# A change to a kernel

A Trainium2 kernel in raw Bass for eight cores. Each change is traced through the code before it is run; then its result is given, and at the end why.

## The inputs

From the reference program:

~~~python
D_MODEL = 1024
BATCH = 8
SEQ = 2048
DEPTH = 2
GRID_W = 64
CTX_LEN = 256
RET_HEADS = 4
RET_DIM = 64
RET_W = RET_HEADS * RET_DIM
RET_CHUNK = 128
MLA_HEADS = 8
MLA_NOPE = 64
MLA_ROPE = 32
MLA_V = 64
MLA_Q_RANK = 256
MLA_KV_RANK = 128
MLA_W = MLA_HEADS * MLA_V
POOL_GROUPS = 4
POOL_WINDOWS = (2, 4, 8, 16)
POOL_W = D_MODEL - RET_W - MLA_W
POOL_GDIM = POOL_W // POOL_GROUPS
MIX_W = RET_W + MLA_W + POOL_W
IN_SIZES = (RET_W, RET_W, RET_W, RET_W, MLA_Q_RANK, MLA_KV_RANK, MLA_ROPE, POOL_W)
IN_W = sum(IN_SIZES)
D_FF = 4 * D_MODEL
Q_BLOCK = 128
ROPE_BASE = 10000.0
EPS = 1e-6
def setup_inputs(seed: int = 0) -> dict:
    key = jax.random.key(seed)
    ks = jax.random.split(key, 20)
    f32 = jnp.float32
    def nrm(k, shape, fan_in):
        return jax.random.normal(k, shape, f32) * (fan_in ** -0.5)
    def gain(k, shape):
        return 1.0 + 0.02 * jax.random.normal(k, shape, f32)
    base = 1.0 - 2.0 ** (-5.0 - jnp.arange(RET_HEADS, dtype=f32))
    logit = jnp.log(base) - jnp.log1p(-base)
    ret_decay_logit = jnp.broadcast_to(logit, (DEPTH, 2, RET_HEADS)) + 0.1 * jax.random.normal(ks[12], (DEPTH, 2, RET_HEADS), f32)
    return {
        "x": jax.random.normal(ks[0], (BATCH, SEQ, D_MODEL), f32),
        "c": jax.random.normal(ks[1], (BATCH, D_MODEL), f32),
        "ctx": jax.random.normal(ks[2], (BATCH, CTX_LEN, D_MODEL), f32),
        "c_ctx": jax.random.normal(ks[3], (D_MODEL,), f32),
        "w_ada": nrm(ks[4], (DEPTH, D_MODEL, 6 * D_MODEL), D_MODEL),
        "b_ada": 0.01 * jax.random.normal(ks[5], (DEPTH, 6 * D_MODEL), f32),
        "norm_mix": gain(ks[6], (DEPTH, D_MODEL)),
        "w_in": nrm(ks[7], (DEPTH, D_MODEL, IN_W), D_MODEL),
        "q_norm": gain(ks[8], (DEPTH, MLA_Q_RANK)),
        "w_uq": nrm(ks[9], (DEPTH, MLA_Q_RANK, MLA_HEADS * (MLA_NOPE + MLA_ROPE)), MLA_Q_RANK),
        "kv_norm": gain(ks[10], (DEPTH, MLA_KV_RANK)),
        "w_ukv": nrm(ks[11], (DEPTH, MLA_KV_RANK, MLA_HEADS * (MLA_NOPE + MLA_V)), MLA_KV_RANK),
        "ret_decay_logit": ret_decay_logit,
        "w_pool": nrm(ks[13], (DEPTH, POOL_GROUPS, POOL_GDIM, POOL_GDIM), POOL_GDIM),
        "pool_scale": 1.0 + 0.1 * jax.random.normal(ks[14], (DEPTH, POOL_W), f32),
        "w_out": nrm(ks[15], (DEPTH, MIX_W, D_MODEL), MIX_W),
        "norm_mlp": gain(ks[16], (DEPTH, D_MODEL)),
        "w_ff1": nrm(ks[17], (DEPTH, D_MODEL, D_FF), D_MODEL),
        "w_ff2": nrm(ks[18], (DEPTH, D_FF, D_MODEL), D_FF),
        "norm_final": gain(ks[19], (D_MODEL,)),
    }
~~~

## The kernel

This version passes the check below. Parts that the changes do not touch are left out, as marked.

~~~python
import numpy as np
from contextlib import ExitStack
import concourse.bass as bass
import concourse.mybir as mybir
from concourse.bass_utils import run_bass_kernel_spmd
F32 = mybir.dt.float32
BF16 = mybir.dt.bfloat16
ALU = mybir.AluOpType
AF = mybir.ActivationFunctionType
AX = mybir.AxisListType
D = 1024
T = 2304
NT = 18
BLK = [(0, 256), (256, 512), (768, 512), (1280, 512), (1792, 512)]
EPS = 1e-6
SCALE_MLA = 96.0 ** -0.5
B_ORDER = [1, 0] + list(range(17, 1, -1))
# ... lines 18 to 21 left out
    def at(self, *key):
        return (self.sem, 0) if Sig.counting else (self.sem, self.n[key])
    def tick(self, *key):
        if Sig.counting:
            assert key not in self.n, key
            self.total += self.step
            self.n[key] = self.total
        else:
            self.told += self.step
            assert self.n[key] == self.told, (key, self.n[key], self.told)
        return self.sem, self.step
class Counting:
    def wait_ge(self, *a, **k):
        return self
# ... lines 36 to 55 left out
def qblocks(l):
    return [0, 1, 2, 3, 4] if l == 0 else [1, 2, 3, 4]
# ... lines 58 to 62 left out
    order = qorder(l)
# ... lines 64 to 69 left out
    for qi, bi in enumerate(order):
# ... lines 71 to 88 left out
def build_nc():
# ... lines 90 to 112 left out
    def bank(b, p0, p1, c0, c1):
        if b < 4:
            o = 512 * (b % 2)
            return ps2[b // 2][p0:p1, o + c0:o + c1]
        if b < 7:
            return ps1[b - 4][p0:p1, c0:c1]
        return psT32[p0:p1, c0:c1]
# ... lines 120 to 122 left out
    H = ar.alloc("H", [128, 8, T], BF16)
# ... lines 124 to 138 left out
    A12 = [ar.alloc("A1", [128, 2, 8, 2], F32), ar.alloc("A2", [128, 2, 8, 2], F32)]
    AF_ = ar.alloc("AFin", [128, 8], F32)
    lg = ar.alloc("lg", [128, 2, 2, 4], F32)
    lg2 = ar.alloc("lg2", [128, 2, 2, 2], F32)
    ones2 = ar.alloc("ones2", [128, 128], BF16)
    small = ar.alloc("small", [128, 64], F32)
    epsb = ar.alloc("epsb", [128, 4], F32)
    base = ar.off
    def own(name, shape, dt, off):
        return ar.alloc(name, shape, dt, off=base + off)
    WqA = own("WqA", [128, 8, 512], BF16, 0)
# ... lines 150 to 152 left out
    kr = own("kr", [128, 2, T], BF16, 16384)
    vbt = own("vbt", [128, NT, 256], BF16, 25600)
    Sbf = own("Sbf", [128, NT, 2, 2, 64], BF16, 34816)
    t1f = [own("t1f", [128, 512], F32, 44032 + 2048 * i) for i in range(2)]
    t2f = [own("t2f", [128, 512], F32, 48128 + 2048 * i) for i in range(2)]
# ... lines 158 to 160 left out
    Sf = [own("Sf", [128, 2, 64], F32, 52480 + 512 * i) for i in range(4)]
    Wv = own("Wv", [128, 8, 256], BF16, 54528)
    SD = [own("SD", [128, 2, 2, 2, 128], BF16, 54528 + 2048 * i) for i in range(2)]
    rope = [own("rope", [128, 2, 512], F32, 58624 + 4096 * i) for i in range(2)]
    kt = own("kt", [128, 4, 256], BF16, 66816)
    vw = [own("vw", [128, 512], BF16, 68864 + 1024 * i) for i in range(4)]
    mconst = own("mconst", [128, 4, 128], F32, 72960)
    efree = own("efree", [128, 2, 128], F32, 75008)
    mtmp = own("mtmp", [128, 2, 128], F32, 76032)
    WkA = own("WkA", [128, 8, 512], BF16, 79872)
    Ust = own("Ust", [128, NT, 2, 64], F32, 88064)
    Wvf = own("Wvf", [128, 8, 256], F32, 88064)
    qr = [own("qr", [128, 2, 512], BF16, 66816 + 2048 * i) for i in range(2)]
    qd = [own("qd", [128, 2, 512], BF16, 70912 + 2048 * i) for i in range(2)]
    sqr = own("sqr", [128, 2, 512], BF16, 75008)
    gs = own("gs", [128, 2, 512], F32, 77056)
    l1 = own("l1", [128, 2, 512], F32, 81152)
# ... lines 178 to 184 stand in the diff
    Wu = own("Wu", [128, 8, 256], BF16, 0)
    Wout_p = own("Wout_p", [128, 2, 1024], BF16, 4096)
# ... lines 187 to 213 left out
    vaug = ar.alloc("vaug", [128, NT, 4, 192], BF16)
    qTh = [ar.alloc("qTh", [128, 512], BF16) for _ in range(QRING)]
    PT = [ar.alloc("PT", [128, 1024], BF16) for _ in range(3)]
    mixm = [ar.alloc("mixm", [128, 4, 512], BF16) for _ in range(2)]
# ... lines 218 to 224 stand in the diff
    wada1 = own("wada", [128, 8, 1024], BF16, 79872)
    ost = [own("ost", [128, 512], F32, 79872 + 2048 * i) for i in range(4)]
    stack = ExitStack()
    def sig(name, step=1):
        return Sig(stack.enter_context(nc.semaphore(name)), step)
    x_in = [sig("x_in%d" % b, 16) for b in range(5)]
    const_in = sig("const_in", 16)
    wada_in = [sig("wada_in%d" % i, 16) for i in range(2)]
    wk_in, wq_in, wg_in, woutr_in = sig("wk_in", 16), sig("wq_in", 16), sig("wg_in", 16), sig("woutr_in", 16)
# ... lines 234 to 236 left out
    ang_in = [sig("angles_in%d" % i, 16) for i in range(2)]
    wuq_in, wukv_in, woutm_in = sig("wuq_in", 16), sig("wukv_in", 16), sig("woutm_in", 16)
    w1_in = [sig("w1_in%d" % i, 16) for i in range(3)]
    w2_in = [sig("w2_in%d" % i, 16) for i in range(3)]
    out_done = [sig("out_done%d" % i, 16) for i in range(4)]
    consts_set = sig("consts_set")
# ... lines 243 to 249 stand in the diff
    pl_pe, pl_act, pl_dve = sig("pool_pe"), sig("pool_act"), sig("pool_dve")
    mp_pe, mp_act, mp_dve = sig("mlaproj_pe"), sig("mlaproj_act"), sig("mlaproj_dve")
    kv_pe, kv_act, kv_dve = sig("kv_pe"), sig("kv_act"), sig("kv_dve")
    s_done, p_done, pv_done, side_pe = sig("s_done"), sig("p_done"), sig("pv_done"), sig("side_pe")
    at_dve, ones_set = sig("att_dve"), sig("ones_set")
# ... lines 255 to 257 left out
    ost_done = sig("ost_done")
# ... lines 259 to 266 left out
    def mod(l, vi, c, w):
        return modT[:, l, vi * 8 + c, w:w + 1]
    def xblk(c, bi):
        t0, n = BLK[bi]
        return X[:, c, t0:t0 + n]
# ... lines 272 to 276 left out
        sp.dma_start(out=cst[:, :], in_=cst_d).then_inc(*const_in.tick())
# ... lines 278 to 281 left out
        sp.dma_start(out=Wvf[:, :, :], in_=w_in_d[l].rearrange("(k p) n -> p k n", p=128)[:, :, 512:768]
                     ).then_inc(*wvf_in.tick(l))
    def sp_x(sp, bi):
        t0, n = BLK[bi]
        sp.dma_start(out=X[:, :, t0:t0 + n], in_=xT_d.rearrange("(c p) t -> p c t", p=128)[:, :, t0:t0 + n]
                     ).then_inc(*x_in[bi].tick())
# ... lines 288 to 370 left out
    def tiles_of(bi):
        return [0, 1] if bi == 0 else list(range(4 * bi - 2, 4 * bi + 2))
    def outs(l):
        return [4, 3, 2, 1] + ([0] if l == 0 else [])
# ... lines 375 to 377 left out
    def pool_wk(pool, l):
        wv = w_in_d[l].rearrange("(k p) n -> p k n", p=128)
        if l:
            pool.wait_ge(*ada_mm.at(1, 5))
        pool.dma_start(out=WkA[:, :, 0:256], in_=wv[:, :, 256:512]).then_inc(*wk_in.tick(l, 0))
        pool.dma_start(out=WkA[:, :, 256:512], in_=wv[:, :, 1984:2240]).then_inc(*wk_in.tick(l, 1))
    def pool_wq(pool, l):
        wv = w_in_d[l].rearrange("(k p) n -> p k n", p=128)
        if l:
            pool.wait_ge(*ff2_done.at(0, 6, 4, 7))
        else:
            pool.wait_ge(*h_done.at(0, 0, 4, 7))
        pool.dma_start(out=WqA[:, :, 0:256], in_=wv[:, :, 0:256]).then_inc(*wq_in.tick(l, 0))
# ... lines 391 to 401 stand in the diff
        what, bi = RT_USES[i]
# ... lines 403 to 411 stand in the diff
        sp.dma_start(out=rope[r][:, :, :], in_=ropeR_d.rearrange("p (a t) -> p a t", a=2)[:, :, (bi - 1) * 512:bi * 512]
                     ).then_inc(*rope_in[r].tick(l, what, bi))
# ... lines 414 to 427 left out
        sp.dma_start(out=mconst[:, :, :], in_=mconst_d.rearrange("p (a i) -> p a i", a=4)).then_inc(*rtab_in.tick(l, 0))
        sp.dma_start(out=efree[:, :, :], in_=efree_d.rearrange("p (a i) -> p a i", a=2)).then_inc(*rtab_in.tick(l, 1))
# ... lines 430 to 477 left out
        ts = tiles_of(bi) if bi < 5 else []
        return [ts[0:2], ts[2:4]]
    def pe_states(pe, l):
# ... lines 481 to 520 left out
        for bi in range(5):
# ... lines 522 to 524 left out
                keys(bi + 1)
            if l == 0 and bi < 3:
# ... lines 527 to 533 stand in the diff
                for p in range(2):
# ... lines 535 to 540 stand in the diff
                if half == 0:
                    pe.wait_ge(*k_act.at(l, "kt", bi))
                sums(bi, half)
    def act_states(act, l):
        def values(bi, half):
            if pairs_of(bi)[half]:
                tb = pairs_of(bi)[half][1]
                act.wait_ge(*k_pe.at(l, "v", tb))
                act.activation(out=vbt[:, tb - 1:tb + 1, :],
                               in_=bank(4 + half, 0, 128, 0, 512).rearrange("p (a e) -> p a e", a=2),
                               func=AF.Copy).then_inc(*k_act.tick(l, "v", tb))
# ... lines 552 to 559 left out
        for bi in range(5):
# ... lines 561 to 572 left out
            for half in range(2):
                if bi < 4:
                    values(bi + 1, half)
                if pairs_of(bi)[half]:
# ... lines 577 to 579 left out
                    act.activation(out=Ust[:, tb - 1:tb + 1, :, :], in_=u5[:, :, :, 1, :],
                                   func=AF.Copy).then_inc(*k_act.tick(l, "ub", tb))
# ... lines 582 to 607 stand in the diff
            for p in range(2):
                dve.wait_ge(*k_pe.at(l, "k", bi, p))
                dve_rope(dve, k_dve, l, "k", bi, p, 2 * p, kr[:, p, t0:t0 + n], "kr")
        def values(bi, half):
            for j, tb in enumerate(pairs_of(bi)[half]):
                dve.wait_ge(*k_act.at(l, "v", tb + 1 - j))
# ... lines 614 to 616 left out
                dve.tensor_tensor(out=vw[tb % 4][:, :].rearrange("p (h d e) -> p h d e", h=4, d=2),
                                  in0=bc(pv, 2, [128, 4, 2, 64]), in1=bc(wk2[:, :, :], 3, [128, 4, 2, 64]),
                                  op=ALU.mult).then_inc(*k_dve.tick(l, "vw", tb))
# ... lines 620 to 627 left out
        for bi in range(5):
# ... lines 629 to 635 left out
            for half in range(2):
                for j, tb in enumerate(pairs_of(bi)[half]):
                    if j == 0:
                        dve.wait_ge(*k_act.at(l, "ub", tb + 1))
                    if tb >= 4:
                        dve.wait_ge(*sf_copied.at(l, tb - 4))
                    for p in range(2):
                        c0 = j * 256 + p * 128
                        u = bank(6, 0, 128, c0, c0 + 64)
                        if tb == 0:
                            dve.tensor_copy(out=Sf[0][:, p, :], in_=u).then_inc(*k_dve.tick(l, "sf", tb, p))
                            continue
                        dve.wait_ge(*k_dve.at(l, "sf", tb - 1, p))
                        dve.scalar_tensor_tensor(out=Sf[tb % 4][:, p, :], in0=Sf[(tb - 1) % 4][:, p, :],
                                                 scalar=G2[:, 0, p:p + 1], in1=u, op0=ALU.mult,
# ... lines 651 to 659 stand in the diff
                dve.scalar_tensor_tensor(out=Ust[:, tb, p, :], in0=Ust[:, s, p, :], scalar=G2[:, 1, p:p + 1],
                                         in1=Ust[:, tb, p, :], op0=ALU.mult,
# ... lines 662 to 708 stand in the diff
                        q0, c0 = (h % 2) * 64, (2 * c + h // 2) * 128
                        ins = pe.matmul(bank(sb[h % 2], 0, 128, c0, c0 + 128),
                                        kr[q0:q0 + 64, h // 2, tb * 128:(tb + 1) * 128],
# ... lines 712 to 741 stand in the diff
                    inter = [(d_, s) for d_, s in ((0, tb - 1 if tb else None), (1, slot_b(tb))) if s is not None]
                    for d_, s in inter:
                        ins = pe.matmul(bank(2 + p, q0, q0 + 64, c * 128, c * 128 + 128), Sbf[q0:q0 + 64, s, d_, p, :],
# ... lines 745 to 756 stand in the diff
    def pair(b, n):
        return ps2[b // 2][:, :].rearrange("p (a i) -> p a i", a=2)[:, :, 0:n]
    def act_outs(act, l):
        order = outs(l)
        def gate(i):
            bi = order[i]
            n = BLK[bi][1]
# ... lines 764 to 770 stand in the diff
        for i, bi in enumerate(order):
# ... lines 772 to 785 stand in the diff
        for i in range(4, len(upairs(l))):
# ... lines 787 to 806 stand in the diff
                                            in0=qr[i % 2][:, p, 0:nt * 128].rearrange("p (c i) -> p c i", c=nt),
                                            in1=bc(tabQ[:, d_, p, :], 1, [128, nt, 128]), op=ALU.mult)
            ins.then_inc(*o_dve.tick(l, "qb", bi))
        def gate(i):
            bi = order[i]
            n = BLK[bi][1]
            dve.wait_ge(*o_act.at(l, "l2", bi))
            dve.scalar_tensor_tensor(out=both(l2, n), in0=both(l2, n), scalar=0.5, in1=both(l1, n), op0=ALU.mult,
                                     op1=ALU.add).then_inc(*o_dve.tick(l, "cm", bi))
        def finish(i):
            bi = order[i]
            n = BLK[bi][1]
            dve.wait_ge(*o_act.at(l, "r", bi))
# ... lines 820 to 832 stand in the diff
                    dve.wait_ge(*o_pe.at(l, "o", order[i - 1]))
                for par in range(2):
                    dve.tensor_tensor(out=SD[g][:, par, :, :, :],
# ... lines 836 to 867 stand in the diff
                       ).then_inc(*woutp_in.tick(l))
        pool.wait_ge(*o_pe.at(l, "g", last))
# ... lines 870 to 874 left out
        tb = upairs(l)[i]
# ... lines 876 to 882 left out
    def act_u(act, l, i):
        tb = upairs(l)[i]
        act.wait_ge(*pl_pe.at(l, "u", i))
        act.activation(out=utok[:, tb:tb + 2, :], in_=bank(4 + i % 4, 0, 128, 0, 512).rearrange("p (a e) -> p a e", a=2),
                       func=AF.Copy).then_inc(*pl_act.tick(l, "u", i))
    def pe_pool(pe, l):
        order = qblocks(l)
        nu = len(upairs(l))
        def fold(half):
            for p in range(2):
                for par in range(2):
                    b = 2 * p + par
# ... lines 895 to 903 stand in the diff
        def pooled(i):
            bi = order[i]
            for p in range(2):
# ... lines 907 to 911 left out
                for j, tb in enumerate(tiles_of(bi)):
                    first, last = tb in (0, 2), tb in (1, NT - 1)
# ... lines 914 to 958 left out
        order = qblocks(l)
        for i, bi in enumerate(order):
# ... lines 961 to 971 left out
    def dve_pool(dve, l):
        for half in range(2):
            for p in range(2):
                for par in range(2):
                    b = 2 * p + par
                    dve.wait_ge(*pl_pe.at(l, "fold", half, b))
                    dve.tensor_copy(out=Wc[64 * par:64 * par + 64, p, half * 512:half * 512 + 512],
                                    in_=bank(b, 64 * par, 64 * par + 64, 0, 512)).then_inc(*pl_dve.tick(l, "fold", half, b))
# ... lines 980 to 982 left out
        for bi in qblocks(l):
# ... lines 984 to 986 left out
        if l == 0:
# ... lines 988 to 994 stand in the diff
                       ).then_inc(*wm2_in.tick(l))
    ANGLES = [("p", bi) for bi in range(1, 5)] + [("q", bi) for bi in range(1, 5)]
    def sp_angles(sp, l, what, bi):
        i = ANGLES.index((what, bi))
        if i >= 2:
            was, b0 = ANGLES[i - 2]
            sp.wait_ge(*(mp_dve.at(l, b0, "r2") if was == "p" else at_dve.at(l, "r1", b0, 1)))
        sp.dma_start(out=rq[i % 2][:, :, :], in_=ropeM_d.rearrange("p (a t) -> p a t", a=2)[:, :, (bi - 1) * 512:bi * 512]
                     ).then_inc(*ang_in[i % 2].tick(l, what, bi))
# ... lines 1004 to 1007 left out
        for bi in range(1, 5):
# ... lines 1009 to 1012 left out
        for bi in range(5):
# ... lines 1014 to 1048 left out
        for bi in range(5):
# ... lines 1050 to 1068 left out
        for bi in range(5):
# ... lines 1070 to 1115 left out
        old = qorder(l)[i // 8]
# ... lines 1117 to 1122 left out
        for bi in qorder(l):
# ... lines 1124 to 1145 left out
        for i, (what, j, bi) in enumerate(KV):
# ... lines 1147 to 1158 left out
        for i, (what, j, bi) in enumerate(KV):
# ... lines 1160 to 1171 left out
        for i, (what, j, bi) in enumerate(KV):
# ... lines 1173 to 1199 left out
        order = qorder(l)
# ... lines 1201 to 1292 left out
    def dve_att(dve, l):
        dve_kv(dve, l)
        order = qorder(l)
# ... lines 1296 to 1298 left out
        for st in att_steps(l):
# ... lines 1300 to 1322 left out
            elif st[0] == "qn":
                bi, j = st[1:]
                n = BLK[bi][1]
                b, _ = side.take("qn", bi, j)
# ... lines 1327 to 1332 left out
            elif st[0] == "fin":
# ... lines 1334 to 1338 left out
                dve.reciprocal(out=rden[o0:o0 + 64, 0:n],
                               in_=bank(4 + h % 2, d0, d0 + 64, 0, n)).then_inc(*at_dve.tick(l, "rden", bi, h))
                dve.wait_ge(*at_dve.at(l, "rden", bi, h))
                if qi >= 2 and h == 0:
                    dve.wait_ge(*side_pe.at(l, "w", order[qi - 2], 7))
                dve.tensor_tensor(out=mixm[qi % 2][o0:o0 + 64, h // 2, 0:n], in0=bank(4 + h % 2, o0, o0 + 64, 0, n),
                                  in1=rden[o0:o0 + 64, 0:n], op=ALU.mult).then_inc(*at_dve.tick(l, "mix", bi, h))
            elif st[0] == "w":
                bi, oc = st[1:]
                if bi != order[-1]:
                    b, _ = side.take("x", bi, oc)
# ... lines 1350 to 1355 stand in the diff
    def mlp_jobs(l):
        return [(g, bi) for g in range(8) for bi in qblocks(l)]
# ... lines 1358 to 1360 left out
    def norm_prev(key, back=1):
        i = norm_seq().index(key)
        return norm_seq()[i - back] if i >= back else None
    def ahead(l, k):
        return (l, 1, qblocks(l)[k]) if k < len(qblocks(l)) else None
# ... lines 1366 to 1368 left out
    def pool_mlp(pool, l):
        last = qorder(l)[-1]
        for g in range(8):
            s = g % 3
            if g == 0:
# ... lines 1374 to 1379 stand in the diff
            pool.dma_start(out=W1[s][:, :, :],
                           in_=w_ff1_d[l].rearrange("(k p) n -> p k n", p=128)[:, :, g * 512:(g + 1) * 512]
                           ).then_inc(*w1_in[s].tick(l, g))
            pool.dma_start(out=W2[s][:, :, :],
                           in_=w_ff2_d[l, g * 512:(g + 1) * 512, :].rearrange("(k p) n -> p k n", p=128)
# ... lines 1385 to 1390 stand in the diff
        for k in range(len(jobs) + 1):
            if k < len(jobs):
# ... lines 1393 to 1400 left out
    def norm_bufs(key):
        i = norm_seq().index(key) % 2
        if key[:2] == (0, 0):
            return n_sq, n_rs[i], n_tf, 7
        return m_sq, m_rs[i], m_tf, 0 if key in (ahead(0, 0), ahead(1, 0)) else 7
    def pe_norm_block(pe, key):
        n = BLK[key[2]][1]
        sq, _, _, b = norm_bufs(key)
# ... lines 1409 to 1414 left out
    def act_norm_squares(act, key):
        l, p, bi = key
        t0, n = BLK[bi]
        if norm_prev(key):
            act.wait_ge(*ss_done.at(*norm_prev(key)))
        if p == 1:
            act.wait_ge(*at_dve.at(l, "x", bi, 7))
# ... lines 1422 to 1425 left out
        act.activation(out=norm_bufs(key)[0][:, :, 0:n], in_=X[:, :, t0:t0 + n], func=AF.Square).then_inc(*sq_done.tick(*key))
    def act_norm_root(act, key):
        l, p, bi = key
        n = BLK[bi][1]
# ... lines 1430 to 1450 stand in the diff
        _, rs, tf, _ = norm_bufs(key)
        dve.wait_ge(*rs_done.at(*key))
# ... lines 1453 to 1459 stand in the diff
                    dve.wait_ge(*out_done[c % 4].at(*was))
# ... lines 1461 to 1473 stand in the diff
        u = 0
        last = qorder(l)[-1]
        for k in range(len(jobs) + 2):
            if k < len(jobs):
# ... lines 1478 to 1483 left out
                if g == 0:
                    pe.wait_ge(*h_done.at(l, 1, bi, 7))
# ... lines 1486 to 1569 left out
    def sp_final(sp):
        bs = qblocks(1)
# ... lines 1572 to 1578 stand in the diff
            sp.wait_ge(*out_done[i].at(bs[-1], 4 + i))
    def pe_program(pe):
# ... lines 1581 to 1618 left out
    def pool_program(pool):
# ... lines 1620 to 1623 left out
        for l in range(2):
# ... lines 1625 to 1635 left out
                pool_ada(pool, 0, 5)
# ... lines 1637 to 1645 stand in the diff
            sp_ret(sp, l)
# ... lines 1647 to 1755 left out
~~~

## The check

Each version is built for the chip and then run in the instruction-level simulator with its race detector on. The run must end, and the outputs must be finite and agree with the reference within bounds. A version can fail by a data race, a semaphore race, a deadlock, NaN or inf, wrong values, a read of memory that it has not written, or a refusal by the build. The simulator fills memory that was never written with NaN and refuses most reads of bytes that still belong to an earlier tile.

## Change 1, to the kernel above

~~~diff
--- before.py
+++ after.py
@@ -178,7 +178,7 @@
     l2 = own("l2", [128, 2, 512], F32, 85248)
     mixr = own("mixr", [128, 2, T], BF16, 89344)
     n_sq = own("sq", [128, 8, 512], BF16, 0)
-    n_tf = [own("tmpf", [128, 512], F32, 8192 + 2048 * i) for i in range(2)]
+    n_tf = [own("tmpf", [128, 512], F32, 8192 + 2048 * i) for i in range(3)]
     n_rs = [own("rs", [128, 512], F32, (77056, 14336)[i]) for i in range(2)]
     wada0 = [own("wada", [128, 8, 1024], BF16, 16384 + 16384 * i) for i in range(2)]
     wadaP = own("wada", [128, 8, 1024], BF16, 67584)
@@ -218,7 +218,7 @@
     W1 = [own("W1", [128, 8, 512], BF16, (0, 34816, 51200)[i]) for i in range(3)]
     W2 = [own("W2", [128, 4, 1024], BF16, (8192, 43008, 59392)[i]) for i in range(3)]
     m_sq = own("sq", [128, 8, 512], BF16, 18432)
-    m_tf = [own("tmpf", [128, 512], F32, 26624 + 2048 * i) for i in range(2)]
+    m_tf = [own("tmpf", [128, 512], F32, (26624, 28672, 16384)[i]) for i in range(3)]
     m_rs = [own("rs", [128, 512], F32, 30720 + 2048 * i) for i in range(2)]
     rl = [own("rl", [128, 512], F32, 67584 + 2048 * i) for i in range(2)]
     h1 = [own("h1", [128, 4, 512], BF16, 71680 + 4096 * i) for i in range(2)]
@@ -243,7 +243,7 @@
     small_act, small_dve = sig("small_act"), sig("small_dve")
     ada_mm, mod_set, a_set = sig("ada_mm"), sig("mod_set"), sig("a_set")
     sq_done, ss_done, ln_done, rs_done = sig("sq_done"), sig("ss_done"), sig("ln_done"), sig("rs_done")
-    tf_done, h_done = sig("tf_done"), sig("h_done")
+    tf_done, h_done = {0: sig("tf_done_dve"), 1: sig("tf_done_pool")}, sig("h_done")
     rt_act, rt_dve = sig("rettab_act"), sig("rettab_dve")
     k_pe, k_act, k_dve, sf_copied = sig("states_pe"), sig("states_act"), sig("states_dve"), sig("states_copied")
     o_pe, o_act, o_dve = sig("retout_pe"), sig("retout_act"), sig("retout_dve")
@@ -391,11 +391,17 @@
         pool.dma_start(out=WqA[:, :, 256:512], in_=wv[:, :, 1728:1984]).then_inc(*wq_in.tick(l, 1))
         pool.dma_start(out=Wg[:, :, :], in_=wv[:, :, 768:1024]).then_inc(*wg_in.tick(l))
     def pool_ret(pool, l):
-        for tb in range(NT):
-            if tb == 6 and l == 0:
+        if l == 0:
+            pool_norm_block(pool, (0, 0, 0))
+            pool_norm_block(pool, (0, 0, 1))
+        for bi in range(5):
+            if l == 0 and bi < 3:
+                pool_norm_block(pool, (0, 0, bi + 2))
+            for tb in tiles_of(bi):
+                pool.wait_ge(*k_dve.at(l, "sf", tb, 1))
+                pool.tensor_copy(out=Sbf[:, tb, 0, :, :], in_=Sf[tb % 4][:, :, :]).then_inc(*sf_copied.tick(l, tb))
+            if l == 0 and bi == 2:
                 pool_wq(pool, l)
-            pool.wait_ge(*k_dve.at(l, "sf", tb, 1))
-            pool.tensor_copy(out=Sbf[:, tb, 0, :, :], in_=Sf[tb % 4][:, :, :]).then_inc(*sf_copied.tick(l, tb))
     RT_USES = [("k", 1), ("k", 2), ("k", 3), ("k", 4), ("q", 2), ("q", 1)]
     RT_BUF = [0, 1, 0, 1, 1, 0]
     def sp_rope(sp, l, i):
@@ -403,9 +409,9 @@
         if i == 2 or i == 3:
             sp.wait_ge(*k_dve.at(l, "t", i - 1, 1))
         elif i == 4:
-            sp.wait_ge(*o_dve.at(l, "t", 4, 1))
+            sp.wait_ge(*o_dve.at(l, "t", 4, 0))
         elif i == 5:
-            sp.wait_ge(*o_dve.at(l, "t", 3, 1))
+            sp.wait_ge(*o_dve.at(l, "t", 3, 0))
         elif l:
             sp.wait_ge(*ff2_done.at(0, 5, 4, 7))
         r = RT_BUF[i]
@@ -527,7 +533,7 @@
                 pe.wait_ge(*ln_done.at(0, 0, bi + 2))
             elif l and bi == 0:
                 pe.wait_ge(*ln_done.at(1, 0, 4))
-            pe.wait_ge(*(k_dve.at(l, "kr", bi) if bi else k_dve.at(l, "t", 0, 1)))
+            pe.wait_ge(*(k_dve.at(l, "kr", bi, 1) if bi else k_dve.at(l, "t", 0, 1)))
             if bi:
                 pe.wait_ge(*k_act.at(l, "kt", bi - 1))
             for j, tb in enumerate(tiles_of(bi)):
@@ -535,6 +541,9 @@
                     ins = pe.transpose(psT[:, j * 256 + p * 128:j * 256 + p * 128 + 128],
                                        kr[:, p, tb * 128:(tb + 1) * 128], ident[:, :])
             ins.then_inc(*k_pe.tick(l, "tr", bi))
+            if bi == 4:
+                pe.wait_ge(*wq_in.at(l, 1))
+                pe_queries(pe, l, 0, 0)
             for half in range(2):
                 if bi < 4:
                     values(bi + 1, half)
@@ -582,26 +591,26 @@
                 if l == 0 and bi < 2 and half == 0:
                     act_norm_squares(act, (0, 0, bi + 3))
         act_ret_decays(act, l)
-        for bi in (0, 4, 3, 2, 1):
-            ts = tiles_of(bi)
-            act.wait_ge(*k_dve.at(l, "sb", ts[0], 1))
-            act.activation(out=Sbf[:, ts[0]:ts[-1] + 1, 1, :, :], in_=Ust[:, ts[0]:ts[-1] + 1, :, :],
-                           func=AF.Copy).then_inc(*k_act.tick(l, "sb", bi))
+        act_back(act, l, 0)
+        act_back(act, l, 4)
+    def act_back(act, l, bi):
+        ts = tiles_of(bi)
+        act.wait_ge(*k_dve.at(l, "sb", ts[0], 1))
+        act.activation(out=Sbf[:, ts[0]:ts[-1] + 1, 1, :, :], in_=Ust[:, ts[0]:ts[-1] + 1, :, :],
+                       func=AF.Copy).then_inc(*k_act.tick(l, "sb", bi))
     def dve_rope(dve, sg, l, what, bi, p, ba, out, key):
         n = BLK[bi][1]
         if bi == 0:
             dve.tensor_copy(out=out, in_=bank(ba, 0, 128, 0, n)).then_inc(*sg.tick(l, "t", bi, p))
         else:
             tab, there = rope_tab(l, what, bi)
-            if p == 0:
-                dve.wait_ge(*there)
+            dve.wait_ge(*there)
             dve.tensor_tensor(out=t1f[p][:, :], in0=bank(ba, 0, 128, 0, n), in1=tab[:, 0, :], op=ALU.mult)
             dve.tensor_tensor(out=t2f[p][:, :], in0=bank(ba + 1, 0, 128, 0, n), in1=tab[:, 1, :],
                               op=ALU.mult).then_inc(*sg.tick(l, "t", bi, p))
             dve.wait_ge(*sg.at(l, "t", bi, p))
-            ins = dve.tensor_tensor(out=out, in0=t1f[p][:, :], in1=t2f[p][:, :], op=ALU.add)
-            if p == 1:
-                ins.then_inc(*sg.tick(l, key, bi))
+            dve.tensor_tensor(out=out, in0=t1f[p][:, :], in1=t2f[p][:, :],
+                              op=ALU.add).then_inc(*sg.tick(l, key, bi, p))
     def dve_states(dve, l):
         def keys(bi):
             t0, n = BLK[bi]
@@ -651,9 +660,11 @@
                                                  op1=ALU.add).then_inc(*k_dve.tick(l, "sf", tb, p))
                 if bi < 4:
                     values(bi + 1, half)
-    def dve_scan_back(dve, l):
-        for tb in B_ORDER[1:]:
+    def dve_scan_back(dve, l, bi):
+        for tb in reversed(tiles_of(bi)):
             s = slot_b(tb)
+            if s is None:
+                continue
             for p in range(2):
                 if s != B_ORDER[0]:
                     dve.wait_ge(*k_dve.at(l, "sb", s, p))
@@ -662,47 +673,43 @@
                                          op1=ALU.add).then_inc(*k_dve.tick(l, "sb", tb, p))
     QB = ((0, 1), (6, 7))
     SB0, SB1 = (4, 5), (2, 3)
+    def pe_queries(pe, l, i, p):
+        bi = outs(l)[i]
+        t0, n = BLK[bi]
+        if i == 0 and p == 0:
+            pe.wait_ge(*k_dve.at(l, "t", 4, 0))
+        elif i == 0:
+            pe.wait_ge(*k_dve.at(l, "sf", NT - 1, 1))
+            pe.wait_ge(*k_act.at(l, "kt", 4))
+        elif p == 0:
+            pe.wait_ge(*o_dve.at(l, "gs", outs(l)[i - 1]))
+        else:
+            pe.wait_ge(*o_dve.at(l, "t", outs(l)[i - 1], 1))
+        for s in range(2 if bi else 1):
+            for k in range(8):
+                ins = pe.matmul(bank(QB[p][s], 0, 128, 0, n), WqA[:, k, s * 256 + p * 128:s * 256 + p * 128 + 128],
+                                H[:, k, t0:t0 + n], start=k == 0, stop=k == 7)
+        ins.then_inc(*o_pe.tick(l, "q", bi, p))
     def pe_outs(pe, l):
         order = outs(l)
-        free = {b: k_act.at(l, "kt", 4) for b in (7,)}
-        free[6] = k_dve.at(l, "sf", NT - 1, 1)
-        for b in (0, 1):
-            free[b] = k_dve.at(l, "t", 4, 0)
-        for b in (2, 3):
-            free[b] = k_dve.at(l, "t", 4, 1)
-        for b in (4, 5):
-            free[b] = k_dve.at(l, "vw", NT - 1)
-        def queries(i):
+        def squares(i):
             bi = order[i]
-            t0, n = BLK[bi]
-            for p in range(2):
-                for s in range(2 if bi else 1):
-                    b = QB[p][s]
-                    pe.wait_ge(*free[b])
-                    free[b] = o_dve.at(l, "t", bi, p)
-                    for k in range(8):
-                        ins = pe.matmul(bank(b, 0, 128, 0, n), WqA[:, k, s * 256 + p * 128:s * 256 + p * 128 + 128],
-                                        H[:, k, t0:t0 + n], start=k == 0, stop=k == 7)
-                ins.then_inc(*o_pe.tick(l, "q", bi, p))
-        def squares(bi):
             n = BLK[bi][1]
             pe.wait_ge(*o_act.at(l, "sq", bi))
+            pe.wait_ge(*o_dve.at(l, "o", bi))
             for p in range(2):
-                pe.wait_ge(*free[p])
-                free[p] = o_act.at(l, "l2", bi)
-                ins = pe.matmul(bank(p, 0, 128, 0, n), ones2[:, :], sqr[:, p, 0:n], start=True, stop=True)
+                ins = pe.matmul(bank(2 + p, 0, 128, 0, n), ones2[:, :], sqr[:, p, 0:n], start=True, stop=True)
             ins.then_inc(*o_pe.tick(l, "ss", bi))
-        pe.wait_ge(*wq_in.at(l, 1))
-        pe.wait_ge(*wg_in.at(l))
-        queries(0)
-        for i, bi in enumerate(order):
-            t0, n = BLK[bi]
-            pe.wait_ge(*o_dve.at(l, "qr" if bi else "t", bi, *(() if bi else (1,))))
+        def scores(i):
+            bi = order[i]
+            for p in range(2):
+                pe.wait_ge(*(o_dve.at(l, "qr", bi, p) if bi else o_dve.at(l, "t", bi, p)))
             for g in range(len(tiles_of(bi)) // 2):
                 sb = (SB0, SB1)[g]
-                for par in range(2):
-                    pe.wait_ge(*free[sb[par]])
-                    free[sb[par]] = o_dve.at(l, "SD", bi, g, par)
+                if g == 0:
+                    pe.wait_ge(*(o_dve.at(l, "SD", order[i - 1], 0, 1) if i else k_dve.at(l, "vw", NT - 1)))
+                else:
+                    pe.wait_ge(*(o_act.at(l, "l2", order[i - 1]) if i else k_dve.at(l, "t", 4, 1)))
                 for c in range(2):
                     tb = tiles_of(bi)[2 * g + c]
                     for h in range(4):
@@ -712,30 +719,28 @@
                                         qr[i % 2][q0:q0 + 64, h // 2, (2 * g + c) * 128:(2 * g + c + 1) * 128],
                                         start=True, stop=True)
                 ins.then_inc(*o_pe.tick(l, "s", bi, g))
-            if i:
-                squares(order[i - 1])
+        def gate(i):
+            bi = order[i]
+            t0, n = BLK[bi]
+            pe.wait_ge(*o_dve.at(l, "t", bi, 0))
             for p in range(2):
-                pe.wait_ge(*free[p])
-                free[p] = o_dve.at(l, "gs", bi)
                 for k in range(8):
                     ins = pe.matmul(bank(p, 0, 128, 0, n), Wg[:, k, p * 128:(p + 1) * 128], H[:, k, t0:t0 + n],
                                     start=k == 0, stop=k == 7)
             ins.then_inc(*o_pe.tick(l, "g", bi))
-            if i + 1 < len(order):
-                queries(i + 1)
-            pe.wait_ge(*o_dve.at(l, "qb", bi))
-            pe.wait_ge(*k_act.at(l, "sb", 1))
-            pe.wait_ge(*sf_copied.at(l, NT - 1))
-            for b in (2, 3):
-                pe.wait_ge(*free[b])
-                free[b] = o_dve.at(l, "o", bi)
+        def products(i):
+            bi = order[i]
+            pe.wait_ge(*o_dve.at(l, "SD", bi, len(tiles_of(bi)) // 2 - 1, 1))
+            if i:
+                pe.wait_ge(*o_act.at(l, "l2", order[i - 1]))
             for c, tb in enumerate(tiles_of(bi)):
-                if c % 2 == 0:
-                    pe.wait_ge(*o_dve.at(l, "SD", bi, c // 2, 1))
                 for h in range(4):
                     q0, p = (h % 2) * 64, h // 2
                     pe.matmul(bank(2 + p, q0, q0 + 64, c * 128, c * 128 + 128), vbt[:, tb, h * 64:(h + 1) * 64],
                               SD[c // 2][:, h % 2, c % 2, p, :], start=c == 0, stop=False)
+            pe.wait_ge(*o_dve.at(l, "qb", bi))
+            pe.wait_ge(*k_act.at(l, "sb", bi))
+            pe.wait_ge(*sf_copied.at(l, NT - 1))
             for c, tb in enumerate(tiles_of(bi)):
                 for h in range(4):
                     q0, p = (h % 2) * 64, h // 2
@@ -745,12 +750,26 @@
                                         qd[d_][q0:q0 + 64, p, c * 128:(c + 1) * 128],
                                         start=False, stop=d_ == inter[-1][0] and tb == tiles_of(bi)[-1])
             ins.then_inc(*o_pe.tick(l, "o", bi))
+        pe_queries(pe, l, 0, 1)
+        pe.wait_ge(*wg_in.at(l))
+        for i in range(len(order)):
+            if i:
+                squares(i - 1)
+            if i + 1 < len(order):
+                pe_queries(pe, l, i + 1, 1)
+            scores(i)
+            gate(i)
+            products(i)
+            if i + 1 < len(order):
+                pe_queries(pe, l, i + 1, 0)
         pe.wait_ge(*wu_in.at(l))
         for i in range(len(upairs(l))):
             if i == 4:
-                squares(order[-1])
-            if i < 4:
-                pe.wait_ge(*free[4 + i])
+                squares(len(order) - 1)
+            if i in (0, 1):
+                pe.wait_ge(*o_dve.at(l, "SD", order[-1], 0, i))
+            elif i in (2, 3):
+                pe.wait_ge(*o_dve.at(l, "t", order[-1], 1))
             pe_u(pe, l, i)
     def both(t, n):
         return t[:, :, 0:n]
@@ -764,7 +783,7 @@
             act.wait_ge(*o_pe.at(l, "ss", bi))
             if i:
                 act.wait_ge(*o_dve.at(l, "y", order[i - 1]))
-            act.activation(out=both(l2, n), in_=pair(0, n), func=AF.Ln, bias=epsb[:, 1:2],
+            act.activation(out=both(l2, n), in_=pair(2, n), func=AF.Ln, bias=epsb[:, 1:2],
                            scale=1.0 / 64.0).then_inc(*o_act.tick(l, "l2", bi))
             act.wait_ge(*o_dve.at(l, "cm", bi))
             act.activation(out=both(l2, n), in_=both(l2, n), func=AF.Exp, scale=-1.0).then_inc(*o_act.tick(l, "r", bi))
@@ -772,14 +791,16 @@
             n = BLK[bi][1]
             if i:
                 gate(i - 1)
+            act.wait_ge(*o_pe.at(l, "o", bi))
+            if i:
+                act.wait_ge(*o_pe.at(l, "ss", order[i - 1]))
+            act.activation(out=both(sqr, n), in_=pair(2, n), func=AF.Square).then_inc(*o_act.tick(l, "sq", bi))
             act.wait_ge(*o_dve.at(l, "gs", bi))
             act.activation(out=both(l1, n), in_=both(gs, n), func=AF.Exp, scale=-1.0).then_inc(*o_act.tick(l, "e", bi))
             act.wait_ge(*o_act.at(l, "e", bi))
             act.activation(out=both(l1, n), in_=both(l1, n), func=AF.Ln, bias=epsb[:, 2:3]).then_inc(*o_act.tick(l, "l1", bi))
-            act.wait_ge(*o_pe.at(l, "o", bi))
-            if i:
-                act.wait_ge(*o_pe.at(l, "ss", order[i - 1]))
-            act.activation(out=both(sqr, n), in_=pair(2, n), func=AF.Square).then_inc(*o_act.tick(l, "sq", bi))
+            if i + 1 < len(order) and order[i + 1]:
+                act_back(act, l, order[i + 1])
         for i in range(4):
             act_u(act, l, i)
         gate(len(order) - 1)
@@ -787,20 +808,20 @@
             act_u(act, l, i)
     def dve_outs(dve, l):
         order = outs(l)
-        def queries(i):
+        def queries(i, p):
             bi = order[i]
             n = BLK[bi][1]
-            for p in range(2):
-                dve.wait_ge(*o_pe.at(l, "q", bi, p))
-                if i >= 2 and p == 0:
-                    dve.wait_ge(*o_pe.at(l, "s", order[i - 2], len(tiles_of(order[i - 2])) // 2 - 1))
-                dve_rope(dve, o_dve, l, "q", bi, p, QB[p][0], qr[i % 2][:, p, 0:n], "qr")
+            dve.wait_ge(*o_pe.at(l, "q", bi, p))
+            if i >= 2:
+                dve.wait_ge(*o_pe.at(l, "s", order[i - 2], len(tiles_of(order[i - 2])) // 2 - 1))
+            dve_rope(dve, o_dve, l, "q", bi, p, QB[p][0], qr[i % 2][:, p, 0:n], "qr")
         def decays(i):
             bi = order[i]
             nt = len(tiles_of(bi))
             if i:
                 dve.wait_ge(*o_pe.at(l, "o", order[i - 1]))
-            dve.wait_ge(*(o_dve.at(l, "qr", bi) if bi else o_dve.at(l, "t", bi, 1)))
+            for p in range(2):
+                dve.wait_ge(*(o_dve.at(l, "qr", bi, p) if bi else o_dve.at(l, "t", bi, p)))
             for d_ in range(2):
                 for p in range(2):
                     ins = dve.tensor_tensor(out=qd[d_][:, p, 0:nt * 128].rearrange("p (c i) -> p c i", c=nt),
@@ -820,13 +841,17 @@
             t0 = BLK[bi][0]
             dve.tensor_tensor(out=mixr[:, :, t0:t0 + n], in0=both(gs, n), in1=both(l2, n),
                               op=ALU.mult).then_inc(*o_dve.tick(l, "y", bi))
-        queries(0)
+        queries(0, 0)
+        dve.wait_ge(*k_act.at(l, "ub", NT - 1))
+        dve_scan_back(dve, l, 0)
+        dve_scan_back(dve, l, 4)
+        queries(0, 1)
         dve.wait_ge(*rt_act.at(l, "tq"))
-        decays(0)
-        dve_scan_back(dve, l)
-        dve.wait_ge(*k_act.at(l, "sb", 1))
         for i, bi in enumerate(order):
             n = BLK[bi][1]
+            if i:
+                queries(i, 0)
+                gate(i - 1)
             for g in range(len(tiles_of(bi)) // 2):
                 dve.wait_ge(*o_pe.at(l, "s", bi, g))
                 if g == 0 and i:
@@ -836,32 +861,30 @@
                                       in0=bank((SB0, SB1)[g][par], 0, 128, 0, 512).rearrange("p (c q i) -> p c q i", c=2, q=2),
                                       in1=bc(Mtab[:, par, :, :], 1, [128, 2, 2, 128]),
                                       op=ALU.mult).then_inc(*o_dve.tick(l, "SD", bi, g, par))
-            if i:
-                gate(i - 1)
+            decays(i)
+            if i + 1 < len(order) and order[i + 1]:
+                dve_scan_back(dve, l, order[i + 1])
             if i:
                 finish(i - 1)
+                dve.wait_ge(*o_dve.at(l, "y", order[i - 1]))
             dve.wait_ge(*o_pe.at(l, "g", bi))
-            if i:
-                dve.wait_ge(*o_dve.at(l, "y", order[i - 1]))
             dve.tensor_scalar(out=both(gs, n), in0=pair(0, n), scalar1=-40.0, scalar2=None,
                               op0=ALU.max).then_inc(*o_dve.tick(l, "gs", bi))
             if i + 1 < len(order):
-                queries(i + 1)
+                queries(i + 1, 1)
             dve.wait_ge(*o_act.at(l, "sq", bi))
             dve.wait_ge(*o_act.at(l, "e", bi))
             dve.wait_ge(*o_dve.at(l, "gs", bi))
             dve.tensor_tensor(out=both(gs, n), in0=pair(2, n), in1=both(gs, n), op=ALU.mult).then_inc(*o_dve.tick(l, "o", bi))
-            if i + 1 < len(order):
-                decays(i + 1)
         dve_wps(dve, l)
         gate(len(order) - 1)
         finish(len(order) - 1)
     def pool_pool(pool, l):
         last = outs(l)[-1]
-        pool.wait_ge(*o_dve.at(l, "t", 1, 1))
+        pool.wait_ge(*o_dve.at(l, "t", 1, 0))
         pool.dma_start(out=bands[:, :, :], in_=bands_d.rearrange("p (a i) -> p a i", a=20)).then_inc(*bands_in.tick(l))
         pool.dma_start(out=WplT[:, :, :], in_=w_pool_d[l].rearrange("p (a c) -> p a c", a=2)).then_inc(*wpl_in.tick(l))
-        pool.wait_ge(*o_pe.at(l, "q", last, 1))
+        pool.wait_ge(*o_pe.at(l, "q", last, 0))
         pool.dma_start(out=Wu[:, :, :], in_=w_in_d[l].rearrange("(k p) n -> p k n", p=128)[:, :, 1440:1696]
                        ).then_inc(*wu_in.tick(l))
         pool.dma_start(out=Wout_p[:, :, :], in_=w_out_d[l, 768:1024, :].rearrange("(k p) n -> p k n", p=128)
@@ -895,9 +918,9 @@
                     if half:
                         pe.wait_ge(*pl_dve.at(l, "fold", 0, b))
                     elif b >= 2:
-                        pe.wait_ge(*o_dve.at(l, "o", outs(l)[-1]))
+                        pe.wait_ge(*o_act.at(l, "l2", outs(l)[-1]))
                     else:
-                        pe.wait_ge(*o_act.at(l, "l2", outs(l)[-1]))
+                        pe.wait_ge(*o_dve.at(l, "gs", outs(l)[-1]))
                     pe.matmul(bank(b, 64 * par, 64 * par + 64, 0, 512), Wps[64 * par:64 * par + 64, p, :],
                               Wout_p[64 * par:64 * par + 64, p, half * 512:half * 512 + 512], start=True,
                               stop=True).then_inc(*pl_pe.tick(l, "fold", half, b))
@@ -988,7 +1011,7 @@
             dve_ada(dve, 0, 3)
     def pool_mproj(pool, l):
         pool.wait_ge(*o_pe.at(l, "o", outs(l)[-1]))
-        pool.wait_ge(*o_dve.at(l, "qr", 1))
+        pool.wait_ge(*o_dve.at(l, "qr", 1, 0))
         pool.dma_start(out=Wm1[:, :, :], in_=w_in_d[l].rearrange("(k p) n -> p k n", p=128)[:, :, 1024:1440]
                        ).then_inc(*wm1_in.tick(l))
         pool.dma_start(out=Wm2[:, :, :], in_=w_in_d[l].rearrange("(k p) n -> p k n", p=128)[:, :, 1632:1728]
@@ -1350,6 +1373,7 @@
                 else:
                     b = LAST_W[oc]
                     if oc == 0:
+                        dve.wait_ge(*at_dve.at(l, "mix", bi, 7))
                         dve_norm_block(dve, ahead(l, 0))
                 dve.wait_ge(*side_pe.at(l, "w", bi, oc))
                 xupdate(dve, l, 2, oc, bi, b).then_inc(*at_dve.tick(l, "x", bi, oc))
@@ -1374,6 +1398,7 @@
                 pool.wait_ge(*side_pe.at(l, "qn", last, 3))
                 pool.wait_ge(*kpe_in.at(l, 7))
             elif g == 1:
+                pool_norm_block(pool, ahead(l, 0))
                 pool.wait_ge(*side_pe.at(l, "w", last, 7))
             elif g >= 3:
                 pool.wait_ge(*ff2_done.at(l, g - 3, 4, 7))
@@ -1385,6 +1410,14 @@
                            ).then_inc(*w2_in[s].tick(l, g))
             if l == 0 and g >= 2:
                 pool_ada(pool, 1, g - 2)
+            if g == 2:
+                for k in range(1, len(qblocks(l))):
+                    pool_norm_block(pool, ahead(l, k))
+        if l == 0:
+            pool_wk(pool, 1)
+            pool_wq(pool, 1)
+        for bi in qblocks(l):
+            pool_norm_block(pool, (l + 1, 0, bi))
     def mlp_uses(l):
         out = []
         jobs = mlp_jobs(l)
@@ -1430,21 +1463,31 @@
         _, rs, _, b = norm_bufs(key)
         act.wait_ge(*ss_done.at(*key))
         old = norm_prev(key, 2)
-        if old:
-            act.wait_ge(*(tf_done.at(*old, 7) if old[0] < 2 else ost_done.at(old[2], 7)))
+        for c in (6, 7) if old else ():
+            act.wait_ge(*(ost_done.at(old[2], c) if (old[0], c) == (2, 6) else tf_done[c % 2].at(*old, c)))
         act.activation(out=rs[:, 0:n], in_=bank(b, 0, 128, 0, n), func=AF.Ln, bias=epsb[:, 0:1]).then_inc(*ln_done.tick(*key))
         act.wait_ge(*ln_done.at(*key))
         act.activation(out=rs[:, 0:n], in_=rs[:, 0:n], func=AF.Exp, scale=-0.5).then_inc(*rs_done.tick(*key))
     def act_norm_shift(act, key):
         l, p, bi = key
         t0, n = BLK[bi]
+        tf, w = norm_bufs(key)[2], int(bi == 0)
         if l == 2:
+            for c in range(1, 8, 2):
+                was = (bi, c - 4) if c >= 4 else (bi - 1, c + 4) if bi > 1 else None
+                if was:
+                    act.wait_ge(*out_done[c % 4].at(*was))
+                act.wait_ge(*tf_done[1].at(*key, c))
+                act.activation(out=ost[c % 4][:, 0:n], in_=tf[c % 3][:, 0:n], func=AF.Copy,
+                               scale=AF_[:, c:c + 1]).then_inc(*h_done.tick(*key, c))
             return
         act.wait_ge(*mod_set.at(l, 3 * p))
+        act.wait_ge(*a_set.at(l, p, 1))
         for c in range(8):
-            act.wait_ge(*tf_done.at(*key, c))
-            act.activation(out=H[:, c, t0:t0 + n], in_=norm_bufs(key)[2][c % 2][:, 0:n], func=AF.Identity,
-                           bias=mod(l, 3 * p, c, int(bi == 0))).then_inc(*h_done.tick(*key, c))
+            act.wait_ge(*tf_done[c % 2].at(*key, c))
+            act.activation(out=H[:, c, t0:t0 + n], in_=tf[c % 3][:, 0:n], func=AF.Identity,
+                           scale=A12[p][:, l, c, w:w + 1] if c % 2 else 1.0,
+                           bias=mod(l, 3 * p, c, w)).then_inc(*h_done.tick(*key, c))
     def dve_norm_block(dve, key):
         l, p, bi = key
         n = BLK[bi][1]
@@ -1453,7 +1496,7 @@
         if l < 2:
             dve.wait_ge(*a_set.at(l, p, 1))
         old = norm_prev(key)
-        for c in range(8):
+        for c in range(0, 8, 2):
             if l == 2:
                 was = (bi, c - 4) if c >= 4 else (old[2], c + 4) if old[0] == 2 else None
                 if was:
@@ -1461,13 +1504,33 @@
                 dve.scalar_tensor_tensor(out=ost[c % 4][:, 0:n], in0=xblk(c, bi), scalar=AF_[:, c:c + 1], in1=rs[:, 0:n],
                                          op0=ALU.mult, op1=ALU.mult).then_inc(*ost_done.tick(bi, c))
                 continue
-            if c >= 2:
-                dve.wait_ge(*h_done.at(*key, c - 2))
+            if c >= 3:
+                dve.wait_ge(*h_done.at(*key, c - 3))
             elif old:
-                dve.wait_ge(*h_done.at(*old, c + 6))
-            dve.scalar_tensor_tensor(out=tf[c % 2][:, 0:n], in0=xblk(c, bi),
+                dve.wait_ge(*h_done.at(*old, (6, 7, 5)[c]))
+            dve.scalar_tensor_tensor(out=tf[c % 3][:, 0:n], in0=xblk(c, bi),
                                      scalar=A12[p][:, l, c, int(bi == 0):int(bi == 0) + 1], in1=rs[:, 0:n],
-                                     op0=ALU.mult, op1=ALU.mult).then_inc(*tf_done.tick(*key, c))
+                                     op0=ALU.mult, op1=ALU.mult).then_inc(*tf_done[0].tick(*key, c))
+    def pool_norm_block(pool, key):
+        l, p, bi = key
+        n = BLK[bi][1]
+        _, rs, tf, _ = norm_bufs(key)
+        pool.wait_ge(*rs_done.at(*key))
+        old = norm_prev(key)
+        for c in range(1, 8, 2):
+            if l == 2:
+                if c >= 7:
+                    pool.wait_ge(*h_done.at(*key, c - 6))
+                elif old[0] == 2 and c == 1:
+                    pool.wait_ge(*h_done.at(*old, 7))
+                elif old[0] == 2:
+                    pool.wait_ge(*h_done.at(*old, {3: 3, 5: 5}[c]))
+            elif c >= 3:
+                pool.wait_ge(*h_done.at(*key, c - 3))
+            elif old:
+                pool.wait_ge(*h_done.at(*old, (6, 7, 5)[c]))
+            pool.tensor_tensor(out=tf[c % 3][:, 0:n], in0=xblk(c, bi), in1=rs[:, 0:n],
+                               op=ALU.mult).then_inc(*tf_done[1].tick(*key, c))
     def pe_mlp(pe, l):
         jobs = mlp_jobs(l)
         uses = mlp_uses(l)
@@ -1572,7 +1635,7 @@
         for bi in bs:
             t0, n = BLK[bi]
             for c in range(8):
-                sp.wait_ge(*ost_done.at(bi, c))
+                sp.wait_ge(*(h_done.at(2, 0, bi, c) if c % 2 else ost_done.at(bi, c)))
                 sp.dma_start(out=outT_d[c * 128:(c + 1) * 128, t0 - 256:t0 - 256 + n],
                              in_=ost[c % 4][:, 0:n]).then_inc(*out_done[c % 4].tick(bi, c))
         for i in range(4):
@@ -1637,9 +1700,6 @@
             stage_over(pool, "pool", l, "proj")
             pool_ones(pool, l)
             pool_mlp(pool, l)
-            if l == 0:
-                pool_wk(pool, 1)
-                pool_wq(pool, 1)
     def sp_program(sp):
         sp_setup(sp)
         for l in range(2):
~~~

### Trace

1. The hunks, in diff order.
 - n_tf gets a third slot at 12288..14336; m_tf gets one at 16384..18432.
 - tf_done becomes two semaphores, one for DVE and one for Pool.
 - pool_ret gains Pool norm blocks and moves pool_wq to after block 2; the rope waits i==4 and i==5 move to "t",bi,0.
 - "kr"/"qr" ticks become per p; pe_queries(0,0) moves into pe_states.
 - act_back and dve_scan_back work per block, spread through the output loop.
 - pe_outs/act_outs/dve_outs are reordered; sum-of-squares moves from banks 0,1 to banks 2,3.
 - pool_pool, fold and pool_mproj waits follow.
 - dve gains a "mix" wait; pool_mlp gains norm blocks, with pool_wk/pool_wq inside it.
 - The norm root, shift and blocks split channels: even on DVE, odd on Pool, and the odd gain is applied on ACT. sp_final waits h_done for odd c.

2. Norm split. Even c: DVE `scalar_tensor_tensor` into tf[c % 3]. Odd c: Pool `tensor_tensor` of X and rs, both SBUF, so GpSimd touches no PSUM. Slots: c=0→0, 1→1, 2→2, 3→0. Writing c=3 waits h_done c=0, c=4 waits c=1, c=7 waits c=4. First uses wait for the old block's last users: slot 0 c=6, slot 1 c=7, slot 2 c=5, which is `(6, 7, 5)[c]`. ACT scales odd channels by A12, after `a_set.at(l, p, 1)`. rs reuse waits on tf_done c=6 and c=7, the last reads of the two engines. Closed.

3. Final norm. Odd c goes Pool tf → ACT ost. c=7 uses slot 1, last used by c=1, and waits h_done c=1 (c-6). c=3 uses slot 0, c=5 slot 2, c=1 slot 1; the next block waits h_done 3, 5 and 7. The ost slot for c=5 waits out_done of (bi,1). SP waits per channel on the engine that wrote it. Closed.

4. PE/DVE order in the output loop, l=0, order [4,3,2,1,0]. PE i=0: q(3,1) into banks 6,7 after "t"(4,1); scores into banks 4,5 and 2,3; gate into banks 0,1 after "t"(4,0); products into 2,3 after SD(4,1,1); q(3,0) into 0,1 after gs(4). DVE i=0: SD, qb, scan of block 3, gs, queries(1,1), then sq and e, then "o". Nothing awaits something issued behind itself. At i=1, squares(0) waits o(4), DVE queries(1,0) waits q(3,0), and gate(0) waits l2(4), which ACT issues first at i=1. No cycle shows.

5. Back states for products. B_ORDER = [1, 0, 17, ..., 2]. Block 4 reads slots 15, 16, 17 and 0; blocks 0 and 4 are copied first. Block 3 reads slot 14 of block 4 and slots 11..13 of its own. `k_act.at(l, "sb", bi)` therefore covers the Sbf bytes of each block. Closed on the Sbf side only; the source Ust remains.

6. Who else owns Ust's bytes? `Ust` is [128, 18, 2, 64] F32 at 88064, 512 bytes per tile, up to 97280. `l2` is [128, 2, 512] F32 at 85248, up to 89344. `mixr` starts at 89344 with 4608 bytes per p. So l2 covers tiles 0, 1 and the first half of tile 2 (89088..89344, Ust[:, 2, 0, :]), and mixr covers the rest. The old code finished the whole scan and `dve.wait_ge(*k_act.at(l, "sb", 1))` before the loop. Both are removed. Does the per-block schedule retire each tile before l2 and mixr arrive?

7. Scan schedule on DVE: block 0 and block 4 before the loop; block 3 (tiles 13..10) at i=0; block 2 (9..6) at i=1; block 1 (5..2) at i=2. Tile 2 therefore stays live, holding its forward product U, until i=2. ACT writes l2 in gate(0), at its i=1: `act.activation(out=both(l2, n), in_=pair(2, n), func=AF.Ln`. With n=512, l2[:, 1, 448:512] lies at 85248+2048+1792 = 89088..89344, exactly Ust[:, 2, 0, :]. U of tile 2, p=0 is lost before its scan reads it.

8. Is the collision also unordered? At DVE i=2, gate(1) ticks "cm"(3). Then come SD, decays(2), `dve_scan_back(dve, l, order[i + 1])` with order[3] = 1, and only then finish(1), whose first wait is `o_act.at(l, "r", bi)`. On ACT at i=2, gate(1) waits "cm"(3) and issues the Exp that writes both(l2, 512) and ticks "r"(3). So Exp may run from "cm"(3) onward, while DVE, after "cm"(3) and before waiting "r"(3), reads and writes Ust[:, 2, 0, :] for tb=2. SD and decays wait for PE products and scores, not for "r"(3). The scan's waits are DVE's own "sb" ticks. Conversely ACT waits on nothing from that scan before Exp. The two engines write the same 256 bytes with no order in either direction. The Trainium skill's architecture page says engines are parallel and synchronise only through semaphores, and calls unsynchronised access to one memory a real hazard.

9. mixr against Ust. finish(0) at DVE i=1 writes block 4, t0=1792: p=0 bytes 92928..93952. Tile 9 is 92672..93184, so Ust[:, 9, 1, :] is overwritten. DVE scanned tile 9 just before, but ACT copies block 2 only at the end of its i=1, after `o_dve.at(l, "gs", 3)`, which DVE issues after waiting for "y"(4). That order is fixed: the copy always takes mixr bytes. This is deterministic corruption, separate from step 8. act_back for block 3, by contrast, precedes gate(0) on ACT, and finish(0) waits for "r"(4), so tiles 10..13 are safe.

10. m_tf[2] at 16384..18432 against layer 1's kr (16384..25600). DVE leaves norm (1,0,4) after waiting h_done c=3 only; Pool's c=5 write and ACT's c=5 read of slot 2 follow separately. kr block 0 writes 16384..16896. Whether the key matmuls of block 0 wait further lies in lines 481 to 520, which are left out; this stays a possible second race, later in the run.

11. Pool order. pool_ret's norm (0,0,2) precedes copies of tiles 0 and 1; DVE needs sf_copied(0) only at tile 4, in block 1. In pool_mlp the last chunk waits ff2_done(0,6,4,7) before the layer-1 norms, and those PE results do not need the norms. No deadlock shows, though some lines are left out.

12. Weighing. First met is layer 0's output loop. Steps 7 and 9 lose data on every schedule, yet each overwrite there is ordered; the overwritten bytes are finite, so NaN is not expected. Step 8 puts an unordered pair, ACT's Exp into l2 and DVE's scan of tile 2, in the same loop at i=2, and the race detector meets it while running. The forecast is a data race on SBUF bytes 89088..89344, with wrong values behind it.

Verdict before the run: it fails with a data race (chance of passing: 3 in 100).

### Result

The version failed with a data race.

~~~text
RaceCondition: Single-core race (core 0)
READ(rope_38_80) without proper synchronization with prior op WRITE(rope_38_80) that updates rope_in1 to 48, but this READ only waited on rope_in1 >= 32. The prior op is SDMA packets on HWDGE queue of SP (qSPDynamicHW) engines 0,1,2,3,4,5,6,7,8,9,10,11,12,13,14,15 (#13 on engine 0).
Prior Instruction I-23774 :  SP DMACopy out=[dt.float32@rope_38_80_set:[[1024, 128], [512, 2], [1, 512]]] in=[dt.float32@ropeR_set+512:[[2048, 256], [1, 1], [1, 512]]] queue=qSPDynamicHW mode=Copy oob_is_err=True cce_op=AluOpType.bypass single_packet=False ant_dge_precooked=False  update:S[rope_in1]+=16
Current Instruction I-18977 : DVE TensorTensor out=[dt.float32@t1f_24_66_set:[[512, 128], [1, 512]]] in=[dt.float32@ps1_2_set:[[512, 128], [1, 512]], dt.float32@rope_38_80_set:[[1024, 128], [1, 512]]] op=AluOpType.mult 
~~~

## Trying a fix

The DVE read of `rope_38_80`, which waited for `rope_in1` >= 32, races with the SP load that raises it to 48. Buffer 1 serves k2, k4 and q2: 16, 32, 48. The read is block 4's p=1 query (`ps1_2` is bank 6). DVE issues `queries(0, 0)`, two scans, then `queries(0, 1)`, but changed `sp_rope` i==4 waits only for "t",4,0. The refill must wait for "t",4,1. Block 3 runs p=1 first, so i==5 is right.

Bytes are also reused too early elsewhere. As steps 7 to 9 show, l2 and mixr take Ust before its scans and copies end. All must precede `gate(0)`; they fit in iteration 0. Step 10's `m_tf[2]` likely meets `kr`, since DVE leaves that norm after h_done c=3; `kr` needs c=5.

~~~diff
--- before.py
+++ after.py
@@ -410,5 +410,5 @@
             sp.wait_ge(*k_dve.at(l, "t", i - 1, 1))
         elif i == 4:
-            sp.wait_ge(*o_dve.at(l, "t", 4, 0))
+            sp.wait_ge(*o_dve.at(l, "t", 4, 1))
         elif i == 5:
             sp.wait_ge(*o_dve.at(l, "t", 3, 0))
@@ -617,4 +617,6 @@
             for p in range(2):
                 dve.wait_ge(*k_pe.at(l, "k", bi, p))
+                if l and bi == 0 and p == 0:
+                    dve.wait_ge(*h_done.at(1, 0, 4, 5))
                 dve_rope(dve, k_dve, l, "k", bi, p, 2 * p, kr[:, p, t0:t0 + n], "kr")
         def values(bi, half):
@@ -800,6 +802,8 @@
             act.wait_ge(*o_act.at(l, "e", bi))
             act.activation(out=both(l1, n), in_=both(l1, n), func=AF.Ln, bias=epsb[:, 2:3]).then_inc(*o_act.tick(l, "l1", bi))
-            if i + 1 < len(order) and order[i + 1]:
-                act_back(act, l, order[i + 1])
+            if i == 0:
+                for b in order[1:4]:
+                    act_back(act, l, b)
+                act.wait_ge(*k_act.at(l, "sb", 1))
         for i in range(4):
             act_u(act, l, i)
@@ -863,6 +867,7 @@
                                       op=ALU.mult).then_inc(*o_dve.tick(l, "SD", bi, g, par))
             decays(i)
-            if i + 1 < len(order) and order[i + 1]:
-                dve_scan_back(dve, l, order[i + 1])
+            if i == 0:
+                for b in order[1:4]:
+                    dve_scan_back(dve, l, b)
             if i:
                 finish(i - 1)
~~~

SP refills buffer 1 only after both halves of block 4 have read it. DVE ends every scan before gs(4), and ACT copies every block before its first write of l2, so mixr, which follows "r"(4), is ordered too. No awaited event sits behind its own waiter in the printed code. The h_done wait assumes that DVE's layer-1 norms precede its states. The third `n_tf` slot may still meet a load in left-out lines. Chance of passing: 70 in 100.

The patched version passed the check.

The pass confirms that waiting for `"t", 4, 1` cures the reported race; the patched version was not run on a chip. No run tested the `Ust` or `kr` hunks alone, and the latter guesses at left-out lines. "All must precede `gate(0)`" is false for the copies of blocks 3 and 2: `l2` does not reach their tiles, so those copies need only precede `finish(0)`. The patch gives up the spread of blocks 2 and 1 over later iterations; the per-block split and initial overlap stay.

## Why change 1 failed

The deciding rule comes from the code: a buffer may be reloaded only after its last reader. Before the change, `sp_rope` waited for the tick of p=1's second multiply, which followed every read of that table. A chip could be harmed too: the Trainium skill's architecture page says engines synchronise only through semaphores, so p=1 could be rotated with block 2's angles (not run).

The trace in hindsight. The trace reached the outcome by a wrong cause. Step 1 listed the rope waits, "move to "t",bi,0", and no later step tested them.

Step 12 is false: "First met is layer 0's output loop". The reported read is in `queries(0, 1)`, before that loop. "a data race on SBUF bytes 89088..89344" is false as forecast: the bytes are `rope[1]`.

Steps 7 to 9 recount correctly as further faults, not run, except that step 7's "forward product" is the direction-1 product `u5[:, :, :, 1, :]`, which the backward scan uses. The patched version has none of them: every scan and copy of `Ust` now comes before `gate(0)`.

Step 11 misplaces a wait: the last weight chunk, `g` = 7, waits for `ff2_done` at (0, 4, 4, 7), and the wait at (0, 6, 4, 7) is in `pool_wq`, which still precedes the layer-1 norms.

Step 10 rested on left-out lines. The patched version adds a wait there, so its pass does not show whether the race was real.

To carry over. When the wait guarding a buffer's reload changes, or the order of its readers does, list every reader of that buffer in the new issue order and check that the awaited tick comes no earlier than the last of them; here p=0 came last for block 3 but p=1 for block 4.
